# A change to a kernel

A Trainium2 kernel in raw Bass. Each change is traced through the code before it is run; then its result is given, and at the end why.

## The inputs

From the reference program:

~~~python
D_MODEL = 1024
BATCH = 1
SEQ = 512
DEPTH = 1
CHUNK = 64
Q_BLOCK = 128
POOL_WIDTH = D_MODEL // 2
POOL_WINDOWS = (2, 4, 8, 16)
N_POOL_GROUPS = len(POOL_WINDOWS)
POOL_GROUP = POOL_WIDTH // N_POOL_GROUPS
SB_HEAD_DIM = 64
SB_HEADS = (D_MODEL // 2) // SB_HEAD_DIM
SB_WIDTH = SB_HEADS * SB_HEAD_DIM
IN_WIDTH = POOL_WIDTH + 3 * SB_WIDTH
N_BRANCHES = 2
D_FF = 4 * D_MODEL
RMS_EPS = 1e-6
DEPTH_2 = 2
N_META = 16
N_A_LAYERS = DEPTH_2 // 2
N_B_LAYERS = DEPTH_2 - N_A_LAYERS
NORM_EPS = 1e-6
GDN_QK_HEADS = 8
GDN_V_HEADS = 16
GDN_DK = 128
GDN_DV = 128
GDN_CONV = 4
GDN_CHUNK = 64
GDN_QK_W = GDN_QK_HEADS * GDN_DK
GDN_V_W = GDN_V_HEADS * GDN_DV
GDN_CONV_W = 2 * GDN_QK_W + GDN_V_W
GDN_IN_W = GDN_CONV_W + GDN_V_W + 2 * GDN_V_HEADS
MLA_HEADS = 16
MLA_NOPE = 128
MLA_ROPE = 64
MLA_V = 128
MLA_Q_RANK = 256
MLA_KV_RANK = 128
MLA_QK = MLA_NOPE + MLA_ROPE
MLA_V_W = MLA_HEADS * MLA_V
MLA_IN_W = MLA_Q_RANK + MLA_V_W
ROPE_THETA = 10000.0
def setup_inputs(seed=0):
    out = dict(first_inputs(seed))
    for name, value in second_inputs(seed + 1).items():
        if name != "x":
            out[name + "_2"] = value
    return out
def setup_inputs(seed=0):
    import zlib
    import numpy as np
    out = dict(_drawn_inputs(seed))
    spreads = {}
    factors = {'pool_scale': 3.732,
     'b_gate': 8.0,
     'g_post_mix': 3.021,
     'g_pre_mlp': 3.278,
     'g_post_mlp': 3.426,
     'pre_norm_2': 2.696,
     'post_norm_2': 3.822,
     'gdn_out_norm_2': 5.064,
     'kv_norm_2': 5.725,
     'kv_latent_norm_2': 5.904,
     'mla_q_latent_norm_2': 8.0}
    for name, (base, spread) in spreads.items():
        noise = np.random.default_rng([zlib.crc32(name.encode()), seed]).standard_normal(out[name].shape)
        drawn = base * np.exp(spread * noise) if base else spread * noise
        out[name] = __import__('jax').numpy.asarray(drawn.astype(out[name].dtype))
    for name, factor in factors.items():
        out[name] = (out[name] * factor).astype(out[name].dtype)
    return out
~~~

## The kernel

This version passes the check below. Parts that the changes do not touch are left out, as marked.

~~~python
import concourse.bass as bass
import numpy as np
from concourse import mybir
from contextlib import ExitStack
F32 = mybir.dt.float32
FR = mybir.dt.float32r
BF16 = mybir.dt.bfloat16
ALU = mybir.AluOpType
ACT = mybir.ActivationFunctionType
AX = mybir.AxisListType
P = 128
D = 1024
KT = D // P
SEQ, META = 512, 16
T = META + SEQ
# ... lines 16 to 18 left out
AHEAD = 2
NG = 4
HG = 4
CHUNKS = 5
LATER = CHUNKS - 1
BIG = 1.0e18
P_U = 0
P_PAIR = P_U + 4
P_GATE = P_PAIR + 16
P_BR = P_GATE + 12
P_OUT = P_BR + 8
# ... lines 30 to 55 left out
def build(nc, A, out):
    ctx = ExitStack()
    with ctx:
# ... lines 59 to 62 left out
        X = sb("x_res", KT * T)[:].rearrange("p (k t) -> p k t", k=KT)
# ... lines 64 to 76 left out
        HS = sb("h_split", 2 * KT * T, FR)[:].rearrange("p (h k t) -> p h k t", h=2, k=KT)
# ... lines 78 to 82 left out
        F = sb("work", 9408)
        with nc.sbuf_tensor("y_split", [P, 2 * KT * T], FR) as yt:
            Y = yt[:].rearrange("p (h k t) -> p h k t", h=2, k=KT)
        OV = sb("ov", 2 * KT * T)
# ... lines 87 to 92 left out
        PS = ctx.enter_context(nc.psum_tensor("ps", [P, 8, 512], F32))
# ... lines 94 to 98 left out
        N1 = norm_scratch(F, 6208, SEQ)
        N2 = norm_scratch(OV, 0, T)
        N2r = norm_scratch(OV, 0, SEQ)
# ... lines 102 to 117 left out
        mixf = F[:, 0:4096].rearrange("p (k t) -> p k t", k=KT)
        acc1 = F[:, 0:4096].rearrange("p (k t) -> p k t", k=KT)
# ... lines 120 to 123 left out
        accT = F[:, 0:KT * T].rearrange("p (k t) -> p k t", k=KT)
        QKV = F[:, KT * T:2 * KT * T].rearrange("p (k t) -> p k t", k=KT)
# ... lines 126 to 144 left out
        zrow = (OV[:, 3584:3584 + T], qs_f[:, 0:T], F[:, 8448:8448 + T], AX2[:, 2560:2560 + T])
# ... lines 146 to 163 left out
        def sem(name):
            if name not in sems:
                sems[name] = ctx.enter_context(nc.semaphore(name))
            return sems[name]
        landed = [sem(f"landed{i}") for i in range(RING)]
        hi_ready = sem("hi_ready")
        lo_ready = sem("lo_ready")
        used = sem("panel_used")
        def mat(i, n=P):
            return mats[0:n, i, 0:n]
        def col(name, i=0, n=P):
            return cols[0:n, COL[name] + i:COL[name] + i + 1]
        def turn(p, i, length):
            return p if i is None else p + i * length
        def split_high(act, p, i=None, length=0):
            s = p % RING
            rounds = 16 * (p // RING + 1)
            act.wait_ge(landed[s], rounds if i is None else rounds + i * (16 * length // RING))
            if p >= RING:
                act.wait_ge(used, turn(p - RING + 1, i, length))
            act.activation(wsp[:, s, 0, :], raw[:, s, :], ACT.Copy).then_inc(hi_ready, 1)
        def split_low(pool, p, i=None, length=0):
            s = p % RING
            pool.wait_ge(hi_ready, turn(p + 1, i, length))
            pool.tensor_tensor(wsp[:, s, 1, :], raw[:, s, :], wsp[:, s, 0, :].bitcast(F32),
                               ALU.subtract).then_inc(lo_ready, 1)
        def mm3(pe, o, wh, wl, xh, xl, start, stop):
            pe.matmul(o, wh, xh, start=start, stop=False)
            pe.matmul(o, wh, xl, start=False, stop=False)
            return pe.matmul(o, wl, xh, start=False, stop=stop)
# ... lines 194 to 198 left out
        def panel(p, kt):
            s = p % RING
            c = slice(kt * P, (kt + 1) * P)
            return wsp[:, s, 0, c], wsp[:, s, 1, c]
        def tile_512(pe, p, b, x, i=None, length=0, x_ready=None, signal=True):
            pe.wait_ge(lo_ready, turn(p + 1, i, length))
            for kt in range(KT):
                if x_ready is not None:
                    pe.wait_ge(*split_ready(x_ready, kt + 1))
                last = mm3(pe, PS[:, b, :], *panel(p, kt), x[:, 0, kt, META:T], x[:, 1, kt, META:T],
                           kt == 0, kt == KT - 1)
            last.then_inc(used, 1)
        def tile_T(pe, p, b, x, i=None, length=0, x_ready=None):
            pe.wait_ge(lo_ready, turn(p + 1, i, length))
            for kt in range(KT):
                if x_ready is not None:
                    pe.wait_ge(*split_ready(x_ready, kt + 1))
                last = mm3t(pe, b, *panel(p, kt), x, kt, kt == 0, kt == KT - 1)
            last.then_inc(used, 1)
        NORMS = ["n1", "nA", "n2", "nB", "n3", "nC", "n4", "nD"]
        SPLITS = ["n1", "n2", "n3", "n4", "n5"]
        ADDS = ["nA", "nB", "nC", "nD"]
        ON_PE = ["n2", "n3", "n4"]
        ON_DVE = ["n1", "nA", "nB", "nC", "nD"]
        def nth(tag, k, per=KT, among=NORMS):
            return per * among.index(tag) + k
        def split_ready(tag, k):
            return sem("norm_lo"), nth(tag, k, among=SPLITS)
        def added(tag, k):
            return sem("norm_added_pool" if k % 2 else "norm_added"), nth(tag, k // 2 + 1, KT // 2, among=ADDS)
        def squares_read(tag, k):
# ... lines 230 to 249 stand in the diff
                    pe.wait_ge(sem("norm_sq"), nth(tag, kt + 1))
                    for a in range(2 if wide else 1):
                        w = HALF if wide else SEQ
                        last = pe.matmul(PS[:, b + a, 0:w], mat(m), N["sq"][kt % 2][:, a * w:(a + 1) * w],
# ... lines 254 to 256 left out
            pe.wait_ge(*squares_read(tag, KT - 1))
            if wide:
                pe.matmul(PS[:, b, 0:HALF], mat(m), N["sum"][:, 0:HALF], start=True, stop=True)
                last = pe.matmul(PS[:, b + 1, 0:HALF], mat(m), N["sum"][:, HALF:T], start=True, stop=True)
# ... lines 261 to 263 left out
        def norm_rsqrt(act, tag, N, wide, b=4):
            if tag in ON_PE:
                act.wait_ge(*squares_read(tag, KT - 1))
            else:
                act.wait_ge(sem("norm_mean"), nth(tag, 1, 1, among=ON_DVE))
            src = acc2(b) if wide else PS[:, b, :]
            dst = two(N["rs"]) if wide else N["rs"]
            act.activation(dst, src, ACT.Ln, bias=col("eps")).then_inc(sem("norm_ln"), 1)
            act.wait_ge(sem("norm_ln"), nth(tag, 1, 1))
            act.activation(N["rs"], N["rs"], ACT.Exp, scale=-0.5).then_inc(sem("norm_rs"), 1)
        def norm_apply(dve, tag, src, gain, N, lo_at, need=None):
            dve.wait_ge(sem("norm_rs"), nth(need or tag, 1, 1))
            for kt in range(KT + 1):
                if kt < KT:
                    if kt >= 2:
                        dve.wait_ge(*split_ready(tag, kt - 1))
# ... lines 280 to 282 left out
                if kt:
                    dve.wait_ge(sem("norm_hi"), nth(tag, kt, among=SPLITS))
# ... lines 285 to 287 left out
        def norm_high(act, tag, N, at):
            for kt in range(KT):
                act.wait_ge(sem("norm_scaled"), nth(tag, kt + 1, among=SPLITS))
                act.activation(at(0, kt), N["tmp"][kt % 2], ACT.Copy).then_inc(sem("norm_hi"), 1)
        def norm_add(dve, tag, src, gain, N, c):
            dve.wait_ge(sem("norm_rs"), nth(tag, 1, 1))
            for kt in range(KT):
# ... lines 295 to 299 left out
                if kt % 2 == 0:
                    dve.wait_ge(sem("norm_branch"), nth(tag, kt + 1, among=ADDS))
# ... lines 302 to 304 left out
        def norm_add_odd(pool, tag, N, c):
            for kt in range(1, KT, 2):
                pool.wait_ge(sem("norm_branch"), nth(tag, kt + 1, among=ADDS))
                pool.tensor_tensor(X[:, kt, c], X[:, kt, c], N["tmp"][1], ALU.add)\
                    .then_inc(sem("norm_added_pool"), 1)
        REAL, ALL = slice(META, T), slice(0, T)
# ... lines 311 to 331 left out
                return ap.rearrange("p (q two b) -> p q two b", two=2, b=2 ** l)[:, :, odd, :]
            return ap.rearrange("p h (q two b) -> p h q two b", two=2, b=2 ** l)[:, :, :, odd, :]
        def gst(i, n, k):
            return i * n + k
# ... lines 336 to 342 stand in the diff
                sp.dma_start(raw[:, p, :], A["w"][p]).then_inc(landed[p], 16)
            sp.dma_start(wp_raw, A["w_pool"]).then_inc(sem("small_in"), 16)
            sp.dma_start(wba_raw, A["w_ba"]).then_inc(sem("small_in"), 16)
            sp.dma_start(X[:, :, 0:META], A["meta"]).then_inc(sem("late_in"), 16)
            sp.dma_start(conv_w[:, :], A["conv"]).then_inc(sem("late_in"), 16)
            sp.dma_start(rows_ab[:, :], A["rows"]).then_inc(sem("late_in"), 16)
            sp.dma_start(rope, A["rope"]).then_inc(sem("late_in"), 16)
            rounds = STREAM // RING
            with sp.Fori(0, rounds - 1) as i:
                for s in range(RING):
                    sp.wait_ge(lo_ready, i * RING + s + 1)
                    sp.dma_start(raw[:, s, :], A["w"][bass.ds(i * RING + RING + s, 1)]
                                 .rearrange("a p n -> p (a n)")).then_inc(landed[s], 16)
            for p in range(rounds * RING, STREAM):
                sp.wait_ge(lo_ready, p - RING + 1)
                sp.dma_start(raw[:, p % RING, :], A["w"][p]).then_inc(landed[p % RING], 16)
            for k in range(KT):
                sp.wait_ge(*added("nD", k))
                sp.dma_start(out[:, k, :], X[:, k, META:T]).then_inc(sem("stored"), 16)
            sp.wait_ge(sem("stored"), 16 * KT)
        @block.gpsimd
        def _(pool):
# ... lines 365 to 376 left out
            with pool.Fori(0, NG) as g:
                for j in range(8):
                    split_low(pool, P_GDN + AHEAD + j, g, 16)
                for c in range(CHUNKS):
# ... lines 381 to 389 left out
                    pool.tensor_tensor(C0[c % 2][0:n, :, 0:n], m,
                                       mats[0:n, LEVEL, 0:n].unsqueeze(1).to_broadcast([n, HG, n]),
                                       ALU.mult).then_inc(sem("g_c0"), 1)
                for s, (l, c) in enumerate(STEPS):
# ... lines 394 to 398 left out
                    pool.tensor_tensor(CL[s % 2][0:n, :, 0:n], M[c][0:n, :, 0:n],
                                       mats[0:n, LEVEL + l, 0:n].unsqueeze(1).to_broadcast([n, HG, n]),
                                       ALU.mult).then_inc(sem("g_cl"), 1)
                for j in range(8, 16):
                    split_low(pool, P_GDN + AHEAD + j, g, 16)
            norm_add_odd(pool, "nC", N2, ALL)
            pool.memset(F[:, 0:KT * T], 0.0).then_inc(sem("acc_zero"), 1)
            for p in range(P_KV + AHEAD, P_MLA + AHEAD):
                split_low(pool, p)
            with pool.Fori(0, NG) as g:
                for j in range(12):
                    split_low(pool, P_MLA + AHEAD + j, g, 12)
            norm_add_odd(pool, "nD", N2r, REAL)
# ... lines 412 to 425 stand in the diff
            act.activation(wp_s[:, 0, :], wp_raw, ACT.Copy).then_inc(sem("wp_hi"), 1)
            act.activation(wba_s[:, 0, :, :], wba_raw.rearrange("p (k n) -> p k n", k=KT), ACT.Copy)\
               .then_inc(sem("wp_hi"), 1)
            act.activation(wba_all[:, 512:608], mats[:, ONES, 0:96], ACT.Copy).then_inc(sem("wp_hi"), 1)
            norm_rsqrt(act, "n1", N1, False)
            norm_high(act, "n1", N1, hs(REAL))
            for g in range(4):
                split_high(act, P_U + g + AHEAD)
                act.wait_ge(used, P_U + g + 1)
                if g:
                    act.wait_ge(sem("pool_lo"), g)
                act.activation(pa[:, PADC:], PS[:, g % 2, :], ACT.Copy).then_inc(sem("proj_ev"), 1)
# ... lines 438 to 442 left out
                act.activation(Y[:, 0, g, REAL], pool_r, ACT.Copy).then_inc(sem("pool_y"), 1)
            with act.Fori(0, 4) as i:
                for j, dst in enumerate((qf, kf, vf)):
                    split_high(act, P_PAIR + AHEAD + j, i, 4)
                    act.wait_ge(used, turn(P_PAIR + j + 1, i, 4))
                    if j == 0:
                        act.wait_ge(sem("pool_y_lo"), 4)
                    act.activation(dst, PS[:, j, :], ACT.Copy, scale=0.125 if j == 0 else 1.0)\
                       .then_inc(sem("proj_ev"), 1)
                split_high(act, P_PAIR + AHEAD + 3, i, 4)
                for j in range(2):
# ... lines 454 to 470 left out
                    if j == 0:
                        act.wait_ge(used, turn(P_PAIR + 4, i, 4))
# ... lines 473 to 483 left out
            with act.Fori(0, 3) as i:
                for j in range(4):
                    b = j % 2
                    split_high(act, P_GATE + AHEAD + j, i, 4)
                    act.wait_ge(used, turn(P_GATE + j + 1, i, 4))
                    act.activation(ge[b], PS[:, b, :], ACT.Exp, scale=-1.0, bias=negb[:, bass.ds(4 + 4 * i + j, 1)])\
                       .then_inc(sem("sig_exp"), 1)
                    sigmoid(act, gst(i, 4, 4 + j + 1), ge[b],
                            gates[:, bass.ds(4 + 4 * i + j, 1), :].rearrange("p a t -> p (a t)"))
            with act.Fori(0, 2) as i:
                for j in range(4):
                    split_high(act, P_BR + AHEAD + j, i, 4)
# ... lines 496 to 510 stand in the diff
                    split_high(act, P_FF + AHEAD + m, r, 16)
                    act.wait_ge(used, turn(P_FF + m + 1, r, 16))
                    if m >= 2:
                        act.wait_ge(sem("ff_sq"), gst(r, 8, m - 1))
                    act.activation(relu[b], PS[:, m % 4, :], ACT.Relu).then_inc(sem("ff_relu"), 1)
                    act.wait_ge(sem("ff_relu"), c)
# ... lines 517 to 523 stand in the diff
            norm_rsqrt(act, "n3", N2, True)
            norm_high(act, "n3", N2, hs(ALL))
            act.wait_ge(sem("ba_rows"), 1)
            act.activation(two(ba_f[0:32, :]), PS[0:32, 6:8, 0:HALF], ACT.Copy).then_inc(sem("ba_copy"), 1)
# ... lines 528 to 545 left out
            with act.Fori(0, NG) as g:
                def lnexp(t):
                    sigmoid(act, nth_conv(g, t), ee[t % 2], ee[t % 2])
                def l2_square(t):
# ... lines 550 to 552 left out
                    act.activation(l2s[t % 2], QKV[:, t, :], ACT.Square).then_inc(sem("l2_sq"), 1)
# ... lines 554 to 562 left out
                for t in range(8):
                    split_high(act, P_GDN + AHEAD + t, g, 16)
                    act.wait_ge(used, turn(P_GDN + t + 1, g, 16))
# ... lines 566 to 587 left out
                def decays(c):
# ... lines 589 to 597 left out
                    act.wait_ge(sem("g_eabs"), gst(g, CHUNKS * HG, (c + 1) * HG))
# ... lines 599 to 619 left out
                def norm_o(c):
# ... lines 621 to 623 left out
                    if c:
                        act.wait_ge(sem("g_store"), at - 1)
                    act.activation(RO[:, :, 0:n], bank(2, n), ACT.Ln, bias=col("eps")).then_inc(sem("g_oln"), 1)
# ... lines 627 to 629 left out
                def exp_z(t):
                    act.wait_ge(sem("z_copy"), gst(g, 4, t + 1))
                    if t:
                        act.wait_ge(sem("z_silu"), gst(g, 4, t))
                    act.activation(zsig, zrow[t], ACT.Exp, scale=-1.0).then_inc(sem("sig_exp"), 1)
# ... lines 635 to 640 stand in the diff
                    n = tokens(c)[1]
                    at = gst(g, CHUNKS, c + 1)
                    if c < 4:
                        split_high(act, P_GDN + AHEAD + 8 + c, g, 16)
                    if c:
                        act.wait_ge(sem("g_gr2"), gst(g, LATER, c))
# ... lines 647 to 653 left out
                    act.activation(VN[0:n, :, :], PS[0:n, 3, :].rearrange("p (h n) -> p h n", h=HG),
# ... lines 655 to 658 left out
                    act.activation(SQO[:, :, 0:n], bank(4, n), ACT.Square).then_inc(sem("g_sqo"), 1)
                    if c != 3:
                        sigmoid_z(min(c, 3))
                norm_o(CHUNKS - 1)
                split_high(act, P_GDN + AHEAD + 12, g, 16)
                for t in range(4):
                    high_y(t)
                for t in range(1, 4):
                    split_high(act, P_GDN + AHEAD + 12 + t, g, 16)
            norm_squares(act, "nC", lambda k: accT[:, k, :], N2, ready=lambda k: (sem("g_add"), 8 * (NG + 1)))
            norm_rsqrt(act, "nC", N2, True)
            norm_squares(act, "n4", lambda k: X[:, k, :], N2, ready=lambda k: added("nC", k))
            norm_rsqrt(act, "n4", N2, True)
            split_high(act, P_KV + AHEAD)
            norm_high(act, "n4", N2, hs(ALL))
            act.wait_ge(used, P_KV + 1)
            act.activation(two(N2["sq"][0]), acc2(0), ACT.Square).then_inc(sem("lat_act"), 1)
            act.wait_ge(sem("lat_pe"), 1)
            act.activation(two(rt[0]), acc2(6), ACT.Ln, bias=col("eps")).then_inc(sem("lat_act"), 1)
# ... lines 678 to 683 left out
            act.wait_ge(used, P_KV + 3)
            norm_high(act, "n5", N2, hs(ALL))
            for t in range(2):
                split_high(act, P_KV + AHEAD + 3 + t)
                act.wait_ge(used, P_KV + 3 + t + 1)
                act.activation(N2r["sq"][t], PS[:, t, :], ACT.Square).then_inc(sem("lat_act"), 1)
            act.wait_ge(sem("lat_pe"), 2)
            act.activation(N2r["rs"], PS[:, 4, :], ACT.Ln, bias=col("eps")).then_inc(sem("lat_act"), 1)
            act.wait_ge(sem("lat_act"), 7)
            act.activation(N2r["rs"], N2r["rs"], ACT.Exp, scale=-0.5).then_inc(sem("lat_act"), 1)
            for t in range(2):
                act.wait_ge(sem("lat_dve"), 6 + 2 * t)
                act.activation(cq[:, 0, t, :], N2r["tmp"][t], ACT.Copy).then_inc(sem("lat_act"), 1)
            SCALE = float(192 ** -0.5)
            with act.Fori(0, NG) as g:
# ... lines 699 to 703 left out
                act.wait_ge(used, turn(P_MLA + 2, g, 12))
# ... lines 705 to 751 left out
                for t in range(4):
                    act.wait_ge(sem("z_y"), gst(g, 4, 16 + t + 1))
                    if t == 0:
                        act.wait_ge(sem("m_o"), gst(g, 16, 16))
                    act.activation(Y[:, 0, t, REAL], mz[t], ACT.Copy).then_inc(sem("z_hi"), 1)
                for t in range(2, 5):
                    split_high(act, P_MLA + AHEAD + 7 + t, g, 12)
            norm_squares(act, "nD", lambda k: accT[:, k, REAL], N2r, ready=lambda k: (sem("m_add"), 8 * (NG + 1)))
            norm_rsqrt(act, "nD", N2r, False)
        @block.vector
        def _(dve):
            def heads(ap, n, w):
                return ap.unsqueeze(2).to_broadcast([n, HG, w])
            def mat_h(i, n):
                return mats[0:n, i, 0:n].unsqueeze(1).to_broadcast([n, HG, n])
# ... lines 767 to 770 left out
            def bank(b, n, w, parts=HG):
                return PS[0:n, b, 0:parts * P].rearrange("p (h n) -> p h n", h=parts)[:, :, 0:w]
            dve.memset(tiny[:, 8:9], 0.0).then_inc(sem("br_free"), 2)
            dve.memset(tiny[:, 9:10], 0.0).then_inc(sem("mix_ev"), 2)
# ... lines 775 to 788 left out
            for g in range(4):
                dve.wait_ge(sem("proj_ev"), g + 1)
                src, w = pa, 1
                for k in range(g + 1):
# ... lines 793 to 798 left out
                    src, w = dst, 2 * w
# ... lines 800 to 802 left out
                dve.scalar_tensor_tensor(out=pool_r, in0=src[:, PADC:], scalar=1.0 / w, in1=pa[:, PADC:],
                                         op0=ALU.mult, op1=ALU.subtract).then_inc(sem("pool_a"), 1)
# ... lines 805 to 847 left out
            with dve.Fori(0, 2) as i:
                for j in range(4):
                    b, c = j % 2, gst(i, 4, j + 1)
                    def gate(at):
                        return gates[:, bass.ds(4 * i + j + at, 1), :].rearrange("p a t -> p (a t)")
                    dve.wait_ge(used, turn(P_BR + j + 1, i, 4))
                    dve.tensor_tensor(br_a[b], PS[:, 2 * b, :], gate(0), ALU.mult).then_inc(sem("br_t"), 1)
                    dve.tensor_tensor(br_b[b], PS[:, 2 * b + 1, :], gate(8), ALU.mult)\
# ... lines 856 to 858 left out
                    dve.tensor_tensor(br_a[b], br_a[b], br_b[b], ALU.add).then_inc(sem("br_sum"), 1)
                    dve.wait_ge(sem("br_hi"), c)
                    def at(part):
# ... lines 862 to 878 stand in the diff
                    dve.tensor_tensor(relu2[b], relu[b], relu[b], ALU.mult).then_inc(sem("ff_sq"), 1)
                    dve.wait_ge(sem("ff_sq"), c)
                    dve.wait_ge(sem("ff_hi"), c)
                    dve.tensor_tensor(Y[:, 1, m, REAL], relu2[b], Y[:, 0, m, REAL].bitcast(F32), ALU.subtract)\
                       .then_inc(sem("ff_lo"), 1)
                for m in range(8):
                    dve.wait_ge(used, turn(P_FF + 8 + m + 1, r, 16))
# ... lines 886 to 892 stand in the diff
            ba = PS[:, 6, 0:160].rearrange("p (c n) -> p c n", c=CHUNKS)
            dve.wait_ge(sem("ba_act"), 1)
            dt_row = rows_ab[:, 16:32].unsqueeze(1).to_broadcast([P, CHUNKS, 16])
            dve.tensor_tensor(ba_e[:, 1, :, :], ba[:, :, 16:32], dt_row, ALU.add).then_inc(sem("ba_dve"), 1)
            dve.tensor_scalar(ba_e[:, 0, :, :], ba_e[:, 0, :, :], 1.0, None, ALU.add).then_inc(sem("ba_dve"), 1)
# ... lines 898 to 901 left out
            dve.scalar_tensor_tensor(out=ba_e[:, 1, :, :], in0=ba_e[:, 1, :, :], scalar=0.0,
                                     in1=ba_e[:, 2, :, :], op0=ALU.max, op1=ALU.add).then_inc(sem("ba_dve"), 1)
            dve.wait_ge(sem("ba_dve"), 4)
            dve.wait_ge(sem("ba_act"), 2)
            dve.tensor_tensor(ba_e[:, 1, :, :], ba_e[:, 1, :, :],
                              al_e.unsqueeze(1).to_broadcast([P, CHUNKS, 16]), ALU.mult).then_inc(sem("ba_dve"), 1)
            dve.wait_ge(sem("ba_dve"), 5)
            dve.tensor_scalar(sm[:, 1, :, :], ba_e[:, 1, :, :], -1.0, None, ALU.mult).then_inc(sem("ba_dve"), 1)
# ... lines 910 to 914 left out
            dve.tensor_tensor(sm[:, 3, :, :], sm[:, 3, :, :], sm[:, 0, :, :], ALU.mult).then_inc(sem("ba_dve"), 1)
# ... lines 916 to 918 left out
            dve.memset(tiny[:, 8:9], 0.0).then_inc(sem("g_add"), 8)
            with dve.Fori(0, NG) as g:
# ... lines 921 to 923 left out
                dve.tensor_copy(cwg[:, :], conv_w[:, bass.ds(32 * g, 32)]).then_inc(sem("g_smg"), 1)
# ... lines 925 to 928 left out
                def gated(t):
                    dve.wait_ge(sem("sigmoid"), nth_conv(g, t))
                    dve.tensor_tensor(QKV[:, t, :], cv[t % 2], ee[t % 2], ALU.mult).then_inc(sem("g_act"), 1)
# ... lines 932 to 980 left out
                for s in range(NS + 1):
# ... lines 982 to 994 left out
                    if s < CHUNKS:
# ... lines 996 to 998 left out
                        dve.tensor_tensor(a, a, mat_h(TRI_U, n), ALU.mult).then_inc(sem("g_at2"), 1)
# ... lines 1000 to 1008 left out
                def store(c):
                    o, n = tokens(c)
                    dve.wait_ge(sem("g_ro"), gst(g, CHUNKS, c + 1))
                    dve.tensor_tensor(QKV[:, 4:8, o:o + n], bank(4, P, n), RO[:, :, 0:n], ALU.mult)\
                       .then_inc(sem("g_store"), 1)
                def copy_z(t):
                    dve.wait_ge(used, turn(P_GDN + 8 + t + 1, g, 16))
                    dve.tensor_copy(two(zrow[t]), acc2(6)).then_inc(sem("z_copy"), 1)
                def silu_z(t):
# ... lines 1018 to 1028 stand in the diff
                       .then_inc(sem("z_lo"), 1)
                for c in range(CHUNKS):
                    o, n = tokens(c)
                    at, later = gst(g, CHUNKS, c + 1), gst(g, LATER, c)
# ... lines 1033 to 1037 left out
                    dve.tensor_tensor(VB[0:n, :, :], bank(1, n, P), heads(smg[0:n, 0, c, :], n, P), ALU.mult)\
# ... lines 1039 to 1047 left out
                    if c < LATER:
                        if c:
                            dve.wait_ge(sem("g_su"), later)
                        for q in range(2):
                            dve.tensor_tensor(KD[0:n, 2 * q:2 * q + 2, :],
                                              PS[0:n, 0, q * P:(q + 1) * P].unsqueeze(1).to_broadcast([n, 2, P]),
                                              smg[0:n, 4, c, 2 * q:2 * q + 2].unsqueeze(2).to_broadcast([n, 2, P]),
                                              ALU.mult).then_inc(sem("g_kd"), 1)
                    if c:
# ... lines 1057 to 1061 left out
                        dve.tensor_tensor(by_pair(QD[:, :, 0:n]), by_pair(QD[:, :, 0:n]),
                                          pairs(QKV[:, 0:2, o:o + n], P, n), ALU.mult).then_inc(sem("g_qd"), 1)
# ... lines 1064 to 1068 left out
                    if c < LATER:
                        dve.wait_ge(sem("g_su"), gst(g, LATER, c + 1))
                        if c:
                            dve.wait_ge(sem("g_s1"), gst(g, LATER - 1, c))
                            dve.tensor_tensor(S, SD, bank(5, P, P), ALU.add).then_inc(sem("g_s"), 1)
                        else:
# ... lines 1075 to 1088 stand in the diff
                    if m % 2 == 0:
                        dve.wait_ge(used, turn(P_GDN + 12 + m // 2 + 1, g, 16))
                    dve.wait_ge(sem("g_add"), gst(g, 8, m + 1))
                    dve.tensor_tensor(two(accT[:, m, :]), two(accT[:, m, :]), acc2(2 * (m % 2)), ALU.add)\
                       .then_inc(sem("g_add"), 1)
            norm_sum(dve, "nC", N2)
            norm_add(dve, "nC", lambda k: accT[:, k, :], "post_norm_0", N2, ALL)
            norm_apply(dve, "n4", lambda k: X[:, k, :], "kv_norm", N2, hs(ALL))
            dve.wait_ge(sem("lat_act"), 3)
            dve.scalar_tensor_tensor(out=two(rt[1]), in0=acc2(0), scalar=col("kv_latent_norm"), in1=two(rt[0]),
                                     op0=ALU.mult, op1=ALU.mult).then_inc(sem("lat_dve"), 1)
# ... lines 1100 to 1102 left out
            dve.wait_ge(used, P_KV + 3)
            dve.tensor_tensor(two(rk[0]), acc2(2), two(rope[:, 0, :]), ALU.mult).then_inc(sem("lat_dve"), 1)
            dve.tensor_tensor(two(rk[1]), acc2(4), two(rope[:, 1, :]), ALU.mult).then_inc(sem("lat_dve"), 1)
            dve.wait_ge(sem("lat_dve"), 4)
            dve.tensor_tensor(krope, rk[0], rk[1], ALU.add).then_inc(sem("lat_dve"), 1)
            norm_apply(dve, "n5", lambda k: X[:, k, :], "pre_norm_1", N2, hs(ALL), need="n4")
            for t in range(2):
                dve.wait_ge(sem("lat_act"), 8)
                dve.scalar_tensor_tensor(out=N2r["tmp"][t], in0=PS[:, t, :], scalar=col("q_latent_norm", t),
                                         in1=N2r["rs"], op0=ALU.mult, op1=ALU.mult).then_inc(sem("lat_dve"), 1)
# ... lines 1113 to 1116 left out
            dve.memset(tiny[:, 8:9], 0.0).then_inc(sem("m_add"), 8)
            with dve.Fori(0, NG) as g:
                dve.wait_ge(used, turn(P_MLA + 1, g, 12))
# ... lines 1120 to 1122 left out
                dve.wait_ge(used, turn(P_MLA + 3, g, 12))
# ... lines 1124 to 1138 left out
                def gate_y(t):
                    dve.wait_ge(sem("z_silu"), gst(g, 4, 16 + t + 1))
                    dve.wait_ge(sem("m_oev"), gst(g, 16, 4 * t + 4))
                    dve.tensor_tensor(mz[t], QN[:, t, :], mz[t], ALU.mult).then_inc(sem("z_y"), 1)
# ... lines 1143 to 1188 left out
                for m in range(8):
                    if m % 2 == 0:
                        dve.wait_ge(used, turn(P_MLA + 7 + m // 2 + 1, g, 12))
                    dve.wait_ge(sem("m_add"), gst(g, 8, m + 1))
                    dve.tensor_tensor(accT[:, m, REAL], accT[:, m, REAL], PS[:, m % 4, :], ALU.add)\
                       .then_inc(sem("m_add"), 1)
            norm_sum(dve, "nD", N2r)
            norm_add(dve, "nD", lambda k: accT[:, k, REAL], "post_norm_1", N2r, REAL)
        @block.tensor
        def _(pe):
            def quads(b, h, n, w):
                return PS[0:n, b, h * P:h * P + w]
            def pool_map(g):
                pe.wait_ge(sem("wp_lo"), 1)
                pe.wait_ge(sem("pool_lo"), g + 1)
                c = slice(g * P, (g + 1) * P)
                mm3(pe, PS[:, 2, :], wp_s[:, 0, c], wp_s[:, 1, c], pool_c[0], pool_c[1], True, True)\
# ... lines 1206 to 1217 stand in the diff
            pe.wait_ge(sem("const_act"), 5)
            with pe.Fori(0, 4) as i:
                for j in range(3):
                    tile_512(pe, P_PAIR + j, j, HS, i, 4)
                def scores(j):
                    r = slice(64 * j, 64 * j + 64)
# ... lines 1224 to 1249 left out
                pe.wait_ge(sem("proj_ev"), gst(i, 3, 4 + 2))
                scores(0)
                tile_512(pe, P_PAIR + 3, 0, HS, i, 4)
                pe.wait_ge(sem("proj_ev"), gst(i, 3, 4 + 3))
# ... lines 1254 to 1268 left out
            with pe.Fori(0, 2) as i:
                for j in range(4):
                    pe.wait_ge(lo_ready, turn(P_BR + j + 1, i, 4))
                    pe.wait_ge(sem("br_free"), gst(i, 4, j + 1))
                    for kt in range(KT):
                        last = mm3(pe, PS[:, 2 * (j % 2) + kt // 4, :], *panel(P_BR + j, kt),
                                   Y[:, 0, kt, REAL], Y[:, 1, kt, REAL], kt % 4 == 0, kt % 4 == 3)
                    last.then_inc(used, 1)
            pe.wait_ge(sem("br_lo"), 8)
            with pe.Fori(0, 2) as i:
                for j in range(4):
                    pe.wait_ge(sem("mix_ev"), gst(i, 4, j + 1))
# ... lines 1281 to 1287 stand in the diff
                    pe.wait_ge(*split_ready("n2", kt + 1))
                    for m in range(2):
                        last = mm3(pe, PS[:, m, :], *panel(P_FF + m, kt), HS[:, 0, kt, REAL], HS[:, 1, kt, REAL],
                                   kt == 0, kt == KT - 1)
                        if kt == KT - 1:
                            last.then_inc(used, 1)
                for m in range(2, 8):
                    if m >= 4:
                        pe.wait_ge(sem("ff_relu"), gst(r, 8, m - 3))
                    else:
                        pe.wait_ge(sem("ff_add"), gst(r, 8, m + 5))
                    tile_512(pe, P_FF + m, m % 4, HS, r, 16)
                pe.wait_ge(sem("ff_relu"), gst(r, 8, 8))
                for m in range(8):
                    if m >= 4:
                        pe.wait_ge(sem("ff_add"), gst(r, 8, 8 + m - 3))
                    pe.wait_ge(lo_ready, turn(P_FF + 8 + m + 1, r, 16))
                    for kt in range(KT):
                        if m == 0:
                            pe.wait_ge(sem("ff_lo"), gst(r, 8, kt + 1))
# ... lines 1308 to 1313 stand in the diff
                pe.wait_ge(*split_ready("n3", kt + 1))
                w = [wba_all[:, part * 256 + 32 * kt:part * 256 + 32 * kt + P] for part in range(2)]
                last = mm3t(pe, 6, *w, HS, kt, kt == 0, kt == KT - 1)
            last.then_inc(sem("ba_rows"), 1)
# ... lines 1318 to 1328 left out
            with pe.Fori(0, NG) as g:
# ... lines 1330 to 1337 left out
                for t in range(8):
                    if t < 2:
                        pe.wait_ge(sem("g_add"), gst(g, 8, 8))
# ... lines 1341 to 1505 left out
                        pe.wait_ge(sem("g_store"), at - 1)
# ... lines 1507 to 1522 left out
                for t in range(4):
                    pe.wait_ge(lo_ready, turn(P_GDN + 12 + t + 1, g, 16))
                    for half in range(2):
                        m = 2 * t + half
                        if m >= 2:
                            pe.wait_ge(sem("g_add"), gst(g, 8, 8 + m - 1))
# ... lines 1529 to 1533 left out
                    last.then_inc(used, 1)
            norm_mean(pe, "nC", N2, True)
            norm_mean(pe, "n4", N2, True)
            pe.wait_ge(lo_ready, P_KV + 3)
            pe.wait_ge(sem("norm_rs"), nth("n4", 1, 1))
            for kt in range(KT):
                pe.wait_ge(*split_ready("n4", kt + 1))
                for t in range(3):
                    last = mm3t(pe, 2 * t, *panel(P_KV + t, kt), HS, kt, kt == 0, kt == KT - 1)
                    if kt == KT - 1:
                        last.then_inc(used, 1)
            pe.wait_ge(sem("lat_act"), 1)
            for a in range(2):
                last = pe.matmul(PS[:, 6 + a, 0:HALF], mat(MEAN_128), N2["sq"][0][:, a * HALF:(a + 1) * HALF],
# ... lines 1548 to 1550 left out
            for t in range(2):
                tile_512(pe, P_KV + 3 + t, t, HS, x_ready="n5" if t == 0 else None)
            pe.wait_ge(sem("lat_act"), 6)
            pe.wait_ge(sem("lat_dve"), 5)
            for t in range(2):
                last = pe.matmul(PS[:, 4, :], mat(MEAN_256), N2r["sq"][t], start=t == 0, stop=t == 1)
# ... lines 1557 to 1565 stand in the diff
                                   True, True)
                last.then_inc(sem("m_kn"), 1)
                s = P_MLA % RING
                for c in range(CHUNKS):
                    o = tokens(c)[0]
                    pe.wait_ge(sem("kn_ev"), gst(g, 4, c // 2 + 1))
                    last = mm3(pe, PS[:, c, :], ckv[:, 0, o:o + P], ckv[:, 1, o:o + P],
                               wsp[:, s, 0, 512:1024], wsp[:, s, 1, 512:1024], True, True)
                last.then_inc(used, 1)
                for q in range(2):
                    pe.wait_ge(lo_ready, turn(P_MLA + 1 + q + 1, g, 12))
# ... lines 1577 to 1586 left out
                    last.then_inc(used, 1)
# ... lines 1588 to 1635 left out
                for t in range(4):
                    pe.wait_ge(lo_ready, turn(P_MLA + 7 + t + 1, g, 12))
                    for half in range(2):
                        m = 2 * t + half
                        if m >= 4:
                            pe.wait_ge(sem("m_add"), gst(g, 8, 8 + m - 3))
                        for kt in range(4):
                            if m == 0:
                                pe.wait_ge(sem("z_lo"), gst(g, 4, 16 + kt + 1))
                            last = mm3(pe, PS[:, m % 4, :], *panel(P_MLA + 7 + t, 4 * half + kt),
# ... lines 1646 to 1652 stand in the diff
def host_layout(inp):
    f = {k: np.asarray(v) for k, v in inp.items()}
    def feature_major(x):
        return np.ascontiguousarray(x.T.reshape(-1, P, x.shape[0]).transpose(1, 0, 2))
# ... lines 1657 to 1734 left out
def kernel(**inputs):
# ... lines 1736 to 1739 left out
    A = {k[3:]: nc.dram_tensor(k, v.shape, mybir.dt.from_np(v.dtype), kind="ExternalInput").ap()
# ... lines 1741 to 1746 left out
~~~

## The check

Each version is built for the chip and then run in the instruction-level simulator with its race detector on. The run must end, and the outputs must be finite and agree with the reference within bounds. A version can fail by a data race, a semaphore race, a deadlock, NaN or inf, wrong values, a read of memory that it has not written, or a refusal by the build. The simulator fills memory that was never written with NaN and refuses most reads of bytes that still belong to an earlier tile.

## Change 1, to the kernel above

~~~diff
--- before.py
+++ after.py
@@ -230,20 +230,24 @@
             if tag in ON_PE:
                 return sem("norm_acc"), nth(tag, k + 1, among=ON_PE)
             return sem("norm_sum"), nth(tag, max(1, k), KT - 1, among=ON_DVE)
+        def norm_square(act, tag, src, N, kt, ready=None):
+            if ready is not None:
+                act.wait_ge(*ready(kt))
+            if kt >= 2:
+                act.wait_ge(*squares_read(tag, kt - 2))
+            act.activation(N["sq"][kt % 2], src(kt), ACT.Square).then_inc(sem("norm_sq"), 1)
         def norm_squares(act, tag, src, N, ready=None):
             for kt in range(KT):
-                if ready is not None:
-                    act.wait_ge(*ready(kt))
-                if kt >= 2:
-                    act.wait_ge(*squares_read(tag, kt - 2))
-                act.activation(N["sq"][kt % 2], src(kt), ACT.Square).then_inc(sem("norm_sq"), 1)
+                norm_square(act, tag, src, N, kt, ready)
+        def norm_sum_step(dve, tag, N, kt):
+            dve.wait_ge(sem("norm_sq"), nth(tag, kt + 1))
+            if kt > 1:
+                dve.wait_ge(*squares_read(tag, kt - 1))
+            dve.tensor_tensor(N["sum"], N["sq"][0] if kt == 1 else N["sum"], N["sq"][kt % 2],
+                              ALU.add).then_inc(sem("norm_sum"), 1)
         def norm_sum(dve, tag, N):
             for kt in range(1, KT):
-                dve.wait_ge(sem("norm_sq"), nth(tag, kt + 1))
-                if kt > 1:
-                    dve.wait_ge(*squares_read(tag, kt - 1))
-                dve.tensor_tensor(N["sum"], N["sq"][0] if kt == 1 else N["sum"], N["sq"][kt % 2],
-                                  ALU.add).then_inc(sem("norm_sum"), 1)
+                norm_sum_step(dve, tag, N, kt)
         def norm_mean(pe, tag, N, wide, b=4, m=MEAN_D):
             if tag in ON_PE:
                 for kt in range(KT):
@@ -336,7 +340,8 @@
         block = ctx.enter_context(nc.Block())
         @block.sync
         def _(sp):
-            sp.dma_start(X[:, :, META:T], A["x"]).then_inc(sem("x_in"), 16)
+            for q in range(4):
+                sp.dma_start(X[:, 2 * q:2 * q + 2, META:T], A["x"][:, 2 * q:2 * q + 2, :]).then_inc(sem(f"x_in{q}"), 16)
             sp.dma_start(cols[:, :], A["cols"]).then_inc(sem("consts_in"), 16)
             sp.dma_start(mats, A["mats"]).then_inc(sem("consts_in"), 16)
             for p in range(RING):
@@ -412,14 +417,13 @@
         @block.scalar
         def _(act):
             act.preload_act_table_set("natural_log_exp_and_others")
+            norm_squares(act, "n1", lambda k: X[:, k, REAL], N1, ready=lambda k: (sem(f"x_in{k // 2}"), 16))
             act.wait_ge(sem("consts_in"), 32)
             act.activation(ones_r[:, 0, :], mats[:, NEG_TRI, :], ACT.Copy).then_inc(sem("const_act"), 1)
             act.activation(ones_r[:, 1, :], mats[:, NEG_ONES, :], ACT.Copy).then_inc(sem("const_act"), 1)
             act.activation(mats_b[:, 0, :], mats[:, IDENT, :], ACT.Copy).then_inc(sem("const_act"), 1)
             act.activation(mats_b[:, 1, :], mats[:, MASK_SB, :], ACT.Copy).then_inc(sem("const_act"), 1)
             act.activation(mats_b[:, 2, :], mats[:, MASK_MLA, :], ACT.Copy).then_inc(sem("const_act"), 1)
-            act.wait_ge(sem("x_in"), 16)
-            norm_squares(act, "n1", lambda k: X[:, k, REAL], N1)
             for p in range(AHEAD):
                 split_high(act, p)
             act.wait_ge(sem("small_in"), 32)
@@ -496,15 +500,20 @@
                     act.wait_ge(sem("br_sum"), gst(i, 4, j + 1))
                     act.activation(HS[:, 0, bass.ds(4 * i + j, 1), REAL].rearrange("p a t -> p (a t)"),
                                    br_a[j % 2], ACT.Copy).then_inc(sem("br_hi"), 1)
-            with act.Fori(0, 2) as i:
-                for j in range(4):
-                    split_high(act, P_OUT + AHEAD + j, i, 4)
-            norm_squares(act, "nA", lambda k: mixf[:, k, :], N1, ready=lambda k: (sem("mix_ev"), 2 + k + 1))
+            def square_mix(m):
+                norm_square(act, "nA", lambda k: mixf[:, k, :], N1, m, lambda k: (sem("mix_ev"), 2 + k + 1))
+            for m in range(8):
+                split_high(act, P_OUT + AHEAD + m)
+                if m:
+                    square_mix(m - 1)
+            square_mix(7)
             norm_rsqrt(act, "nA", N1, False)
             norm_squares(act, "n2", lambda k: X[:, k, REAL], N1, ready=lambda k: added("nA", k))
             norm_rsqrt(act, "n2", N1, False)
             norm_high(act, "n2", N1, hs(REAL))
-            with act.Fori(0, 4) as r:
+            def square_ff(m):
+                norm_square(act, "nB", lambda k: acc1[:, k, :], N1, m, lambda k: (sem("ff_add"), 8 + 24 + k + 1))
+            def ff_round(r, last=False):
                 for m in range(8):
                     b = m % 2
                     c = gst(r, 8, m + 1)
@@ -517,7 +526,12 @@
                     act.activation(Y[:, 0, m, REAL], relu[b], ACT.Square).then_inc(sem("ff_hi"), 1)
                 for m in range(8):
                     split_high(act, P_FF + AHEAD + 8 + m, r, 16)
-            norm_squares(act, "nB", lambda k: acc1[:, k, :], N1, ready=lambda k: (sem("ff_add"), 8 + 24 + k + 1))
+                    if last and m:
+                        square_ff(m - 1)
+            with act.Fori(0, 3) as r:
+                ff_round(r)
+            ff_round(3, last=True)
+            square_ff(7)
             norm_rsqrt(act, "nB", N1, False)
             act.wait_ge(sem("late_in"), 64)
             norm_squares(act, "n3", lambda k: X[:, k, :], N2, ready=lambda k: added("nB", k))
@@ -635,6 +649,7 @@
                 def sigmoid_z(t):
                     sigmoid(act, nth_z(g, t), zsig, zsig)
                 def high_y(t):
+                    act.wait_ge(sem("z_y0"), gst(g, 4, t + 1))
                     act.wait_ge(sem("z_y"), gst(g, 4, t + 1))
                     act.activation(Y[:, 0, t, :], zrow[t], ACT.Copy).then_inc(sem("z_hi"), 1)
                 for c in range(CHUNKS):
@@ -862,17 +877,17 @@
                         return HS[:, part, bass.ds(4 * i + j, 1), REAL].rearrange("p a t -> p (a t)")
                     dve.tensor_tensor(at(1), br_a[b], at(0).bitcast(F32), ALU.subtract)\
                        .then_inc(sem("br_lo"), 1)
-            with dve.Fori(0, 2) as i:
-                for j in range(4):
-                    dve.wait_ge(used, turn(P_OUT + j + 1, i, 4))
-                    dve.tensor_copy(mixf[:, bass.ds(4 * i + j, 1), :].rearrange("p a t -> p (a t)"),
-                                    PS[:, j % 2, :]).then_inc(sem("mix_ev"), 1)
-            norm_sum(dve, "nA", N1)
+            for m in range(8):
+                dve.wait_ge(used, P_OUT + m + 1)
+                dve.tensor_copy(mixf[:, m, :], PS[:, m % 2, :]).then_inc(sem("mix_ev"), 1)
+                if m >= 2:
+                    norm_sum_step(dve, "nA", N1, m - 1)
+            norm_sum_step(dve, "nA", N1, 7)
             norm_add(dve, "nA", lambda k: mixf[:, k, :], "g_post_mix", N1, REAL)
             norm_apply(dve, "n2", lambda k: X[:, k, REAL], "g_pre_mlp", N1, hs(REAL))
             dve.wait_ge(sem("acc_zero"), 1)
             dve.memset(tiny[:, 8:9], 0.0).then_inc(sem("ff_add"), 8)
-            with dve.Fori(0, 4) as r:
+            def ff_round(r, last=False):
                 for m in range(8):
                     b, c = m % 2, gst(r, 8, m + 1)
                     dve.wait_ge(sem("ff_relu"), c)
@@ -886,7 +901,12 @@
                     dve.wait_ge(sem("ff_add"), gst(r, 8, m + 1))
                     dve.tensor_tensor(acc1[:, m, :], acc1[:, m, :], PS[:, m % 4, :], ALU.add)\
                        .then_inc(sem("ff_add"), 1)
-            norm_sum(dve, "nB", N1)
+                    if last and m >= 2:
+                        norm_sum_step(dve, "nB", N1, m - 1)
+            with dve.Fori(0, 3) as r:
+                ff_round(r)
+            ff_round(3, last=True)
+            norm_sum_step(dve, "nB", N1, 7)
             norm_add(dve, "nB", lambda k: acc1[:, k, :], "g_post_mlp", N1, REAL)
             dve.wait_ge(sem("late_in"), 64)
             norm_apply(dve, "n3", lambda k: X[:, k, :], "pre_norm_0", N2, hs(ALL))
@@ -1018,11 +1038,13 @@
                     dve.wait_ge(sem("z_copy"), gst(g, 4, t + 1))
                     dve.wait_ge(sem("sigmoid"), nth_z(g, t))
                     dve.tensor_tensor(zrow[t], zrow[t], zsig, ALU.mult).then_inc(sem("z_silu"), 1)
-                def gate_y(t):
+                def gate_y(t, c):
+                    r = slice(0, T - P) if c < LATER else slice(T - P, T)
                     dve.wait_ge(sem("z_silu"), gst(g, 4, t + 1))
-                    dve.wait_ge(sem("g_store"), gst(g, CHUNKS, CHUNKS))
-                    dve.scalar_tensor_tensor(out=zrow[t], in0=QKV[:, 4 + t, :], scalar=col("out_norm"),
-                                             in1=zrow[t], op0=ALU.mult, op1=ALU.mult).then_inc(sem("z_y"), 1)
+                    dve.wait_ge(sem("g_store"), gst(g, CHUNKS, c + 1))
+                    dve.scalar_tensor_tensor(out=zrow[t][:, r], in0=QKV[:, 4 + t, r], scalar=col("out_norm"),
+                                             in1=zrow[t][:, r], op0=ALU.mult, op1=ALU.mult)\
+                       .then_inc(sem("z_y0") if c < LATER else sem("z_y"), 1)
                 def low_y(t):
                     dve.wait_ge(sem("z_hi"), gst(g, 4, t + 1))
                     dve.tensor_tensor(Y[:, 1, t, :], zrow[t], Y[:, 0, t, :].bitcast(F32), ALU.subtract)\
@@ -1075,14 +1097,17 @@
                             dve.tensor_copy(S, bank(5, P, P)).then_inc(sem("g_s"), 1)
                     if c != 3:
                         clamp(dve, nth_z(g, min(c, 3)), zsig)
+                for t in range(3):
+                    gate_y(t, LATER - 1)
                 silu_z(3)
-                store(CHUNKS - 1)
-                gate_y(0)
-                gate_y(1)
+                gate_y(3, LATER - 1)
+                store(LATER)
+                gate_y(0, LATER)
+                gate_y(1, LATER)
+                gate_y(2, LATER)
                 low_y(0)
-                gate_y(2)
+                gate_y(3, LATER)
                 low_y(1)
-                gate_y(3)
                 low_y(2)
                 low_y(3)
                 for m in range(8):
@@ -1206,12 +1231,19 @@
                     .then_inc(sem("pool_mm"), 1)
             pe.wait_ge(sem("consts_in"), 32)
             norm_mean(pe, "n1", N1, False)
-            for g in range(4):
-                if g >= 2:
-                    pe.wait_ge(sem("proj_ev"), g - 1)
-                tile_512(pe, P_U + g, g % 2, HS, x_ready="n1" if g == 0 else None)
-                if g:
-                    pool_map(g - 1)
+            pe.wait_ge(lo_ready, P_U + 2)
+            for kt in range(KT):
+                pe.wait_ge(*split_ready("n1", kt + 1))
+                for m in range(2):
+                    last = mm3(pe, PS[:, m, :], *panel(P_U + m, kt), HS[:, 0, kt, REAL], HS[:, 1, kt, REAL],
+                               kt == 0, kt == KT - 1)
+                    if kt == KT - 1:
+                        last.then_inc(used, 1)
+            for g in range(2, 4):
+                pe.wait_ge(sem("proj_ev"), g - 1)
+                tile_512(pe, P_U + g, g % 2, HS)
+                pool_map(g - 2)
+            pool_map(2)
             pool_map(3)
             pe.wait_ge(sem("pool_scaled"), 4)
             pe.wait_ge(sem("proj_ev"), 4)
@@ -1281,7 +1313,7 @@
                     tile_512(pe, P_OUT + j, j % 2, HS, i, 4)
             norm_mean(pe, "nA", N1, False)
             norm_mean(pe, "n2", N1, False)
-            with pe.Fori(0, 4) as r:
+            def ff_round(r, last=False):
                 pe.wait_ge(lo_ready, turn(P_FF + 2, r, 16))
                 pe.wait_ge(sem("ff_add"), gst(r, 8, 6))
                 for kt in range(KT):
@@ -1308,6 +1340,9 @@
                         last = mm3(pe, PS[:, m % 4, :], *panel(P_FF + 8 + m, kt), Y[:, 0, kt, REAL], Y[:, 1, kt, REAL],
                                    kt == 0, kt == KT - 1)
                     last.then_inc(used, 1)
+            with pe.Fori(0, 3) as r:
+                ff_round(r)
+            ff_round(3, last=True)
             norm_mean(pe, "nB", N1, False)
             norm_mean(pe, "n3", N2, True)
             for kt in range(KT):
@@ -1557,9 +1592,10 @@
             last.then_inc(sem("lat_pe"), 1)
             pe.wait_ge(sem("lat_dve"), 9)
             with pe.Fori(0, NG) as g:
-                pe.wait_ge(sem("m_add"), gst(g, 8, 8))
                 pe.wait_ge(lo_ready, turn(P_MLA + 1, g, 12))
-                for h in range(HG):
+                for h in (2, 3, 0, 1):
+                    if h == 0:
+                        pe.wait_ge(sem("m_add"), gst(g, 8, 8))
                     for a in range(2):
                         c = slice(a * HALF, (a + 1) * HALF)
                         last = mm3(pe, PS[:, 2 * h + a, 0:HALF], *panel(P_MLA, h), ckv[:, 0, c], ckv[:, 1, c],
@@ -1646,7 +1682,6 @@
                                        Y[:, 0, kt, REAL], Y[:, 1, kt, REAL], kt == 0, kt == 3)
                     last.then_inc(used, 1)
                 pe.wait_ge(lo_ready, turn(P_MLA + 12, g, 12))
-                pe.wait_ge(sem("m_add"), gst(g, 8, 8 + 8))
                 pe.matmul(PS[:, 7, 0:2], panel(P_MLA + 11, 0)[0], cq[:, 0, 0, 0:2],
                           start=True, stop=True).then_inc(used, 1)
             norm_mean(pe, "nD", N2r, False)
~~~

### Trace

1. Hunks in order.
- Norm helpers: `norm_squares` and `norm_sum` are split into per-tile `norm_square` and `norm_sum_step`.
- Sync: one load of X becomes four, on semaphores `x_in0`..`x_in3`.
- Scalar start: n1 squares move ahead of the `consts_in` wait.
- Scalar, P_OUT and FF: loops unrolled, with nA and nB squares interleaved; the last FF round is inlined.
- Scalar `high_y`: extra wait on `z_y0`.
- Vector: the same interleaving for nA and nB.
- Vector `gate_y`: two column ranges, on `z_y0` and `z_y`.
- Tensor P_U: tiles 0 and 1 together in banks 0 and 1; `pool_map` comes later.
- Tensor FF: last round inlined.
- Tensor MLA: head order 2, 3, 0, 1, with the `m_add` wait before head 0; the `m_add` wait before the dummy matmul is removed.

2. Helpers. Square kt writes `sq[kt % 2]` after `squares_read(kt - 2)`. For nA this is `norm_sum` at nth(max(1, kt-2)): kt=2 waits for sum step 1, which read sq[0] and sq[1]; kt=7 waits for step 5, which read sq[1]. Step kt waits for `norm_sq` kt+1 and for its own earlier add. The bodies match the removed loops.

3. X load. For q=0..3 the slices 0:2, 2:4, 4:6, 6:8 cover all eight tiles. Square k waits for `x_in{k // 2}` at 16, one DMA per semaphore, so the full count means landed data. Does `norm_apply` n1 on Vector read X unordered? It waits for `norm_rs`, which follows the mean, the sums and all eight squares, hence all four loads. A bare `x_in` is no longer incremented; no printed line waits on it, while Vector lines 775 to 788 are left out.

4. n1 squares before the constants. Square takes no bias column. `col("eps")` enters in `norm_rsqrt`, still behind `consts_in`. Square 2 needs Vector's sum step 1; a cycle would need Vector to wait first for a later Scalar instruction, and no printed line shows one. The Trainium skill's page on ScalarE says cheap functions appear in every table set, and `natural_log_exp_and_others` is preloaded.

5. P_U. Tensor waits `lo_ready` ≥ 2; Scalar splits panels 0 and 1 before `norm_high`, so both are available. Banks 0 and 1 accumulate separately, start at kt=0 and stop at kt=7, and `used` reaches 1 and 2. Tile 2 overwrites bank 0 after `proj_ev` 1; tile 3 overwrites bank 1 after `proj_ev` 2. Can delaying `pool_map(0)` behind tile 2 deadlock? Tile 2 needs panel 2, split at the top of Scalar's g=0, and `proj_ev` 1, also in g=0 before the unseen pool lines. Then `pool_map(0)` gets `pool_lo` 1. Tile 3 needs Scalar's g=1: panel 3 and `proj_ev` 2, both before that turn's pool lines; `pool_map(1)` follows. Maps 2 and 3 follow in order. Even if Scalar waits for map g inside turn g, each map is reachable.

6. P_OUT. RING is left out, but the formula `16 * length // RING` with length 4 and constant slots points to a divisor of 4; take 4. Scalar turn m splits panel P_OUT+2+m, waiting `used` ≥ P_OUT+m-1 (tile m-2), then squares m-1 on `mix_ev` ≥ 2+m. Vector copies m, then does step m-1.
- m=2: Scalar squares 1 after copy 1; Vector's step 1 needs squares 0 and 1, both reachable.
- m=5: square 4 needs step 2, done after copy 3; step 4 needs square 4.
- End: square 7 needs step 5, done after copy 6, and `mix_ev` 10; Vector then does step 7.
- Tensor tile m+1 needs panel P_OUT+m+1, split in turn m-1, and copy m-1.
No edge points back, and with a ring of 2 the wait is tile m, also already reachable.

7. Does the scratch N1 (F from 6208) collide with branch buffers still in use? Square 0 waits `mix_ev` 3, that copy waits tile 0, and Tensor waits `br_lo` 8 first. All branch reads precede it.

8. FF. Python round 3 gives `turn(p, 3, 16)` and integer `gst`; `i is None` is false, so landed becomes rounds + 3*(256 // RING), as the loop would give. In Tensor's `ff_round` the parameter `last` is rebound by `last = mm3(...)` before each use; harmless. Scalar squares m-1 on `ff_add` ≥ 32+m, exactly add m-1 of round 3 given the memset's 8. For m=4, Tensor needs `ff_add` 24+8+1=33, add 0, in place; panel 8+4 is split in Scalar's turn 2, ahead of square 1. Vector after add 4 does step 3, needing square 3, in Scalar's turn 4, whose split needs tile 2. No cycle. Could squares overwrite `relu`? Square 0 follows add 0, which follows tile 8, which needed all eight `ff_lo`; safe wherever those buffers lie.

9. `gate_y`. T-P = 400. `ckv[:, 0, o:o + P]` for every chunk keeps o ≤ 400, so chunks consistent with T=528 begin with the 16-token one and the last is 400:528. Stores 0..3 were inside the loop, since only `store(CHUNKS - 1)` stood after it. `gate_y(t, 3)` waits `g_store` 4 and reads 0:400; `store(4)` later writes 400:528, disjoint. `silu_z` 0..2 must be in the loop, since only 3 is after it, and each call waits `z_silu` t+1. The second calls wait `g_store` 5 and touch 400:528 only, so no element is multiplied twice. Both counters rise in order t=0..3, so `high_y(t)` sees both parts. `z_y` still gains 4 per g, 16 in all, matching `16 + t + 1` in MLA. `low_y(t)` follows `z_hi`. Scalar's `norm_o(4)` waits `g_store` 4, before any gate; no deadlock.

10. MLA. Heads 2 and 3 write banks 4 to 7; the outstanding adds read `PS[:, m % 4, :]`, banks 0 to 3. First trip: `lat_dve` 9 follows `lat_act` 8, after the Ln read of bank 4, the earlier acc2(6) read, and the rope reads of acc2(4). Later trips: Tensor passed all four `z_lo`, which follow `z_y`, hence `m_oev` 16 and `z_silu`, so attention and gate reads of those banks should be finished; lines 1124 to 1188 are left out. Head 0 waits `m_add` 8g+8, all earlier adds, so banks 0 to 3 are safe. `m_kn` fires once, after the last head, which completes last because matmuls complete in program order.

11. Removed wait: the dummy writes bank 7, not read by the adds, and only increments `used`. Vector's next use of `used` needs the next trip's count; nD's squares wait `m_add` 40 themselves.

12. Operands are ordinary slices of existing tiles; the semaphore count grows by four, total not printed. No fault followed from the printed lines. The riskiest new access is heads 2 and 3 writing banks 4 to 7 early, closed by the `z_lo` waits and `PS[:, m % 4, :]`. The forecast is a pass, with residual doubt over unseen bank readers and waits.

Verdict before the run: it passes the check (chance of passing: 87 in 100).

### Result

The version passed the check.

## Why change 1 passed

A near version failed with a semaphore race:

~~~text
SemaphoreRace: Activation (I-525) waits for semaphore $107 x_in >= 16, which can be met by SP (I-52) (incremented it to 16) and also by SP (I-58) (incremented it to 112): on hardware the wait may pass after either.
~~~

From that version to this one:

~~~diff
--- before.py
+++ after.py
@@ -341,6 +341,6 @@
         @block.sync
         def _(sp):
-            for k in range(KT):
-                sp.dma_start(X[:, k, META:T], A["x"][:, k, :]).then_inc(sem("x_in"), 16)
+            for q in range(4):
+                sp.dma_start(X[:, 2 * q:2 * q + 2, META:T], A["x"][:, 2 * q:2 * q + 2, :]).then_inc(sem(f"x_in{q}"), 16)
             sp.dma_start(cols[:, :], A["cols"]).then_inc(sem("consts_in"), 16)
             sp.dma_start(mats, A["mats"]).then_inc(sem("consts_in"), 16)
@@ -418,5 +418,5 @@
         def _(act):
             act.preload_act_table_set("natural_log_exp_and_others")
-            norm_squares(act, "n1", lambda k: X[:, k, REAL], N1, ready=lambda k: (sem("x_in"), 16 * (k + 1)))
+            norm_squares(act, "n1", lambda k: X[:, k, REAL], N1, ready=lambda k: (sem(f"x_in{k // 2}"), 16))
             act.wait_ge(sem("consts_in"), 32)
             act.activation(ones_r[:, 0, :], mats[:, NEG_TRI, :], ACT.Copy).then_inc(sem("const_act"), 1)
@@ -681,5 +681,5 @@
                 for t in range(1, 4):
                     split_high(act, P_GDN + AHEAD + 12 + t, g, 16)
-            norm_squares(act, "nC", lambda k: accT[:, k, :], N2, ready=lambda k: (sem("g_add"), 8 * NG + k + 1))
+            norm_squares(act, "nC", lambda k: accT[:, k, :], N2, ready=lambda k: (sem("g_add"), 8 * (NG + 1)))
             norm_rsqrt(act, "nC", N2, True)
             norm_squares(act, "n4", lambda k: X[:, k, :], N2, ready=lambda k: added("nC", k))
@@ -772,5 +772,5 @@
                 for t in range(2, 5):
                     split_high(act, P_MLA + AHEAD + 7 + t, g, 12)
-            norm_squares(act, "nD", lambda k: accT[:, k, REAL], N2r, ready=lambda k: (sem("m_add"), 8 * NG + k + 1))
+            norm_squares(act, "nD", lambda k: accT[:, k, REAL], N2r, ready=lambda k: (sem("m_add"), 8 * (NG + 1)))
             norm_rsqrt(act, "nD", N2r, False)
         @block.vector
~~~

The easiest place to break is the start, where `norm_squares(act, "n1", ...)` now reads X tile by tile while later loads are in flight. In the passing version each of the four loads increments its own semaphore, `sem(f"x_in{q}")`, and square k waits for `sem(f"x_in{k // 2}")` at 16, so only the load that wrote tile k can satisfy it.

The near version put eight loads of 16 on one `x_in` and waited for `16 * (k + 1)`. The message says the wait for `x_in >= 16` can be met by I-52, which takes it to 16, and also by I-58, which takes it to 112 (by the count, the seventh load). The deciding rule is in the message and agrees with the Trainium skill's DMA page: a load runs on up to 16 engines that finish independently, completion is not FIFO, and with two DMAs in flight on one semaphore a wait for a partial count can pass on the other's increments.

The kernel before the change was protected by one load on `x_in` and one wait at 16. The diff also sets the waits of nC and nD back to `8 * (NG + 1)`, as they stood before the change; the message does not name them, and they were not run apart. The run of the near version stopped at this message; whether stale X would reach the output on a chip is not run. Vector's reads of X come behind `norm_rs`, after all eight squares.

The trace in hindsight. Step 3 decided it: it named the new waits and closed them with "one DMA per semaphore, so the full count means landed data", the property the near version lacks. Step 10 misstates what is left out, since the MLA `gate_y` at lines 1139 to 1142, which it uses, is printed. The ring size of 4 in step 6 is an inference, as are the chunk order and the in-loop stores of step 9; in step 10 lines 1124 to 1138 and 1143 to 1188 are left out, so its reads of banks 4 to 7 rest partly on guesses. The simulator pass settles the doubts of steps 3 and 10 for the checker, not for the chip.

To carry over. When one load is split into several so that a consumer can start early, check that every partial wait has a semaphore that no load outside its count increments, unless that load's increment is ordered after the wait or after the increments the wait counts; a partial count reached on a semaphore shared by loads in flight together does not tell which load landed.
